# A change to a kernel

A Trainium2 kernel in raw Bass. Each change is traced through the code before it is run; then its result is given, and at the end why.

## The inputs

From the reference program:

~~~python
D_MODEL = 2048
BATCH = 1
SEQ = 512
DEPTH = 1
DEC_BATCH = 8
DEC_SEQ = 8
PAST_LEN = 4096
PAGE_SIZE = 128
D_HEAD = 128
H_SB = 4
H_DSA = 6
KV_DSA = 2
H_NSA = 6
KV_NSA = 2
G_DSA = H_DSA // KV_DSA
G_NSA = H_NSA // KV_NSA
D_MIX = (H_SB + H_DSA + H_NSA) * D_HEAD
IDX_HEADS = 4
IDX_DIM = 64
DSA_TOPK = 256
CMP_BLOCK = 32
SLC_BLOCK = 64
SLC_TOPN = 16
WINDOW = 512
NUM_BUCKETS = 32
MAX_DISTANCE = 1024
Q_BLOCK = 128
EPS = 1e-6
NEG = -1e30
POS_PAD = 1 << 30
D_IN = sum(math.prod(s) for _, s in SPLITS)
QUERY_KEYS = ('sb_q', 'sb_g', 'dsa_q', 'dsa_g', 'idx_q', 'idx_w', 'nsa_q', 'nsa_g', 'nsa_bg')
kernel_name = 'hybrid_stickbreak_dsa_nsa_step'
_drawn_inputs = setup_inputs
def setup_inputs(seed: int = 0) -> dict:
    key = jax.random.key(seed)
    ks = jax.random.split(key, 18)
    n_pages = PAST_LEN // PAGE_SIZE
    n_pool = (DEC_BATCH * n_pages * 5) // 4
    win_keep = min(WINDOW, PAST_LEN)
    nrm = jax.random.normal
    f32 = jnp.float32
    page_table = jax.random.permutation(ks[7], n_pool)[:DEC_BATCH * n_pages].reshape(DEC_BATCH, n_pages).astype(jnp.int32)
    return {
        'x_prompt': nrm(ks[0], (BATCH, SEQ, D_MODEL), f32),
        'x_sample': nrm(ks[1], (DEC_BATCH, DEC_SEQ, D_MODEL), f32),
        'cache_sb_kv': nrm(ks[2], (DEPTH, n_pool, PAGE_SIZE, 2, H_SB, D_HEAD), f32),
        'cache_dsa_kv': nrm(ks[3], (DEPTH, n_pool, PAGE_SIZE, 2, KV_DSA, D_HEAD), f32),
        'cache_dsa_idx': nrm(ks[4], (DEPTH, n_pool, PAGE_SIZE, IDX_DIM), f32),
        'cache_nsa_kv': nrm(ks[5], (DEPTH, n_pool, PAGE_SIZE, 4, KV_NSA, D_HEAD), f32),
        'state_nsa_win': nrm(ks[6], (DEPTH, DEC_BATCH, win_keep, 2, KV_NSA, D_HEAD), f32),
        'page_table': page_table,
        'w_in': nrm(ks[8], (DEPTH, D_MODEL, D_IN), f32) * D_MODEL ** -0.5,
        'w_out': nrm(ks[9], (DEPTH, D_MIX, D_MODEL), f32) * D_MIX ** -0.5,
        'norm_pre': 1.0 + 0.1 * nrm(ks[10], (DEPTH, D_MODEL), f32),
        'norm_post': 1.0 + 0.1 * nrm(ks[11], (DEPTH, D_MODEL), f32),
        'cmp_pe': 0.5 * nrm(ks[12], (DEPTH, CMP_BLOCK, 2, KV_NSA, D_HEAD), f32),
        'cmp_w1': nrm(ks[13], (DEPTH, 2, KV_NSA, CMP_BLOCK * D_HEAD, D_HEAD), f32) * (CMP_BLOCK * D_HEAD) ** -0.5,
        'cmp_w2': nrm(ks[14], (DEPTH, 2, KV_NSA, D_HEAD, D_HEAD), f32) * D_HEAD ** -0.5,
        'rel_bias': 0.5 * nrm(ks[15], (NUM_BUCKETS, H_DSA + H_NSA), f32),
    }
def setup_inputs(seed=0):
    import zlib
    import numpy as np
    out = dict(_drawn_inputs(seed))
    spreads = {}
    factors = {}
    for name, (base, spread) in spreads.items():
        noise = np.random.default_rng([zlib.crc32(name.encode()), seed]).standard_normal(out[name].shape)
        drawn = base * np.exp(spread * noise) if base else spread * noise
        out[name] = __import__('jax').numpy.asarray(drawn.astype(out[name].dtype))
    for name, factor in factors.items():
        out[name] = (out[name] * factor).astype(out[name].dtype)
    return out
~~~

## The kernel

This version passes the check below. Parts that the changes do not touch are left out, as marked.

~~~python
import math
from contextlib import ExitStack
import numpy as np
import concourse.bass as bass
# ... lines 5 to 10 stand in the diff
AX = mybir.AxisListType
P = 128
D = 2048
SEQ = 512
NB, NT = 8, 8
NS = NB * NT
PAST = 4096
NPG = PAST // P
KEYS = PAST + NT
DH = 128
NBUCK = 32
HB = 12
WIN = 512
CMPB, SLCB = 32, 64
NC = PAST // CMPB
# ... lines 26 to 32 left out
DIN = 7510
KT_IN = D // P
TOK = SEQ + NS
CH = 512
NCH = PAST // CH
PPC = CH // P
# ... lines 39 to 41 left out
NSA_Q, NSA_KC, NSA_KS, NSA_VS, NSA_KW, NSA_VW, NSA_G, NSA_BG = 4420, 5188, 5700, 5956, 6212, 6468, 6724, 7492
DMAX = PAST + NT - 1
LINE = DMAX + P
XW = SEQ + P
XL = XW + P - 1
# ... lines 47 to 64 left out
def constants():
# ... lines 66 to 93 left out
    onehot[bucket(DMAX - y), y] = 1
# ... lines 95 to 99 left out
class Scope:
# ... lines 101 to 103 left out
    def sb(self, name, shape, dt=F32):
        return self.ctx.enter_context(self.nc.sbuf_tensor(f"{self.tag}_{name}", shape, dt))
    def ps(self, name, shape, dt=F32):
        return self.ctx.enter_context(self.nc.psum_tensor(f"{self.tag}_{name}", shape, dt))
    def sem(self, name):
        self.sems.append(self.nc.alloc_semaphore(f"{self.tag}_{name}"))
        return self.sems[-1]
    def clear(self):
# ... lines 112 to 118 stand in the diff
        sq = s.sb("sq", [P, D])
        ss = s.sb("ss", [P, 5])
        rstd = s.sb("rstd", [P, 5])
        gcol = s.sb("gcol", [P, KT_IN])
        table = s.sb("table", [NBUCK, HB])
# ... lines 124 to 135 stand in the diff
        block = ctx.enter_context(nc.Block())
        rows = [P, P, P, P, NS]
        pieces = [(c, min(CH, LINE - c)) for c in range(0, LINE, CH)]
        @block.sync
        def _(sp):
            sp.dma_start(kept.consts[:], io.consts[:, 0:C_KEPT]).then_inc(consts_in, 16)
            sp.dma_start(choices[:].rearrange("p a n -> p (a n)"), io.consts[:, C_SELE:C_PM]).then_inc(choices_in, 16)
            for m in range(5):
                if m >= 2:
                    sp.wait_ge(turned, 4 * (m - 1))
                src = io.xp[m * P:(m + 1) * P, :] if m < 4 else io.xs
                sp.dma_start(x[0:rows[m], m % 2, :], src).then_inc(x_in[m % 2], 16)
                if m == 1:
# ... lines 149 to 151 left out
                    for b in range(NB):
                        to = kept.paired[:].rearrange("o (g c b q) -> o g b c q", g=NB // 2, b=2, q=PPC)[:, b // 2, b % 2]
                        sp.dma_start(to, io.page_table[b:b + 1, :].rearrange("o (c q) -> o c q", q=PPC)).then_inc(pt_in, 16)
            sp.wait_ge(line_copied, len(pieces))
            sp.dma_start(io.line, line[:]).then_inc(line_out, 16)
            sp.wait_ge(line_out, 16)
            sp.wait_ge(pt_in, 16 * (1 + NB))
        @block.gpsimd
        def _(pool):
# ... lines 161 to 166 stand in the diff
            for m in range(5):
                act.wait_ge(x_in[m % 2], 16 * (m // 2 + 1))
                if m:
                    act.wait_ge(squared, m)
                act.activation(sq[0:rows[m], :], x[0:rows[m], m % 2, :], ACT.Square,
                               accum_out=ss[0:rows[m], m:m + 1]).then_inc(squared, 1)
                act.wait_ge(scaled, m + 1)
                act.activation(rstd[0:rows[m], m:m + 1], rstd[0:rows[m], m:m + 1], ACT.Ln).then_inc(rooted, 1)
                act.wait_ge(rooted, 2 * m + 1)
                act.activation(rstd[0:rows[m], m:m + 1], rstd[0:rows[m], m:m + 1], ACT.Exp, scale=-0.5).then_inc(rooted, 1)
            for n, (c, w) in enumerate(pieces):
                act.wait_ge(line_done, n + 1)
                act.copy(line[:, c:c + w], lp[n % 2][:, 0:w]).then_inc(line_copied, 1)
        @block.tensor
        def _(pe):
            pe.wait_ge(consts_in, 16)
            for m in range(5):
                pe.wait_ge(normed, m + 1)
                for q in range(4):
                    n = 4 * m + q
                    if n >= 2:
                        pe.wait_ge(hT_written, n - 1)
                    for k in range(4):
                        last = pe.transpose(tp[n % 2][:, k, 0:rows[m]], x[0:rows[m], m % 2, (4 * q + k) * P:(4 * q + k + 1) * P],
                                            kept.ident[0:rows[m], 0:rows[m]])
                    last.then_inc(turned, 1)
            pe.wait_ge(table_in, 16)
            pe.wait_ge(onehot_in, 16)
            for n, (c, w) in enumerate(pieces):
                if n >= 2:
                    pe.wait_ge(line_copied, n - 1)
                pe.matmul(lp[n % 2][:, 0:w], table[:], onehot[:, c:c + w], start=True, stop=True).then_inc(line_done, 1)
        @block.vector
        def _(dve):
# ... lines 201 to 213 left out
            for m in range(5):
                if m < 4:
                    norm(m + 1)
                r = rows[m]
# ... lines 218 to 295 stand in the diff
    kept.q_nsa = keep.sb("q_nsa", [P, NB, 2, 64])
    kept.q_idx = keep.sb("q_idx", [P, 2, NB, 32])
    kept.k_sb = keep.sb("k_sb", [P, 4, NS])
    kept.k_dsa = keep.sb("k_dsa", [P, 2, NS])
    kept.k_slc = keep.sb("k_slc", [P, 2, NS])
    kept.k_win = keep.sb("k_win", [P, 2, NS])
    kept.k_idx = keep.sb("k_idx", [64, NS])
    kept.w_idx = keep.sb("w_idx", [P, 2])
    kept.gates = keep.sb("gates", [P, 4, 3])
def prepare(nc, io, kept):
    with ExitStack() as ctx:
# ... lines 307 to 313 stand in the diff
        for col, q in ((DSA_Q, kept.q_dsa), (NSA_Q, kept.q_nsa)):
            items += [(col + h * DH, q[:, :, h // 3, h * 8:h * 8 + 8], SCALE) for h in range(6)]
        for col, k, n in ((SB_K, kept.k_sb, 4), (DSA_K, kept.k_dsa, 2), (NSA_KS, kept.k_slc, 2), (NSA_KW, kept.k_win, 2)):
            items += [(col + h * DH, k[:, h, :], None) for h in range(n)]
# ... lines 318 to 321 left out
        def _(sp):
            sp.dma_start(new[:], io.proj[SEQ:TOK, :]).then_inc(new_in, 16)
            sp.wait_ge(zeroed, 5)
            with nc.allow_non_contiguous_dma(reason="a few numbers per row"):
                for b in range(NB):
                    rows = io.proj[SEQ + b * NT:SEQ + b * NT + NT, :]
                    sp.dma_start(kept.w_idx[b % 4 * 32:b % 4 * 32 + 32, b // 4:b // 4 + 1],
                                 rows[:, IDX_W:IDX_W + 4].rearrange("t h -> h t").unsqueeze(2)).then_inc(cols_in, 16)
                    for r in range(3):
                        sp.dma_start(kept.gates[b % 2 * 64:b % 2 * 64 + 48, b // 2, r:r + 1],
                                     rows[:, NSA_BG + 6 * r:NSA_BG + 6 * r + 6].rearrange("t h -> h t").unsqueeze(2)).then_inc(cols_in, 16)
            sp.wait_ge(cols_in, 64 * NB)
        @block.gpsimd
        def _(pool):
            for n, t in enumerate((kept.q_sb, kept.q_dsa, kept.q_nsa, kept.q_idx, kept.gates)):
# ... lines 337 to 352 stand in the diff
            for i, (_, to, scale) in enumerate(items):
                act.wait_ge(turned, i // 8 + 1)
                src = tp[i // 8][:, i % 8, :]
                if scale:
                    act.activation(to, src.rearrange("p (b t) -> p b t", t=NT), ACT.Copy, scale=scale).then_inc(copied, 1)
                else:
                    act.copy(to, src).then_inc(copied, 1)
            act.wait_ge(turned, 4)
            for j in range(2):
                src = tp[3][:, n_full - 24 + j, :].rearrange("p (b t) -> p b t", t=NT)
                for i in range(2):
                    h = 2 * j + i
# ... lines 365 to 371 stand in the diff
            cols = [c for c, _, _ in items] + idx_cols
            for i, c in enumerate(cols):
                last = pe.transpose(tp[i // 8][:, i % 8, :], new[:, c:c + DH], kept.ident[0:NS, 0:NS])
                if i % 8 == 7 or i == total - 1:
                    last.then_inc(turned, 1)
        @block.vector
        def _(dve):
            dve.wait_ge(gated, 1)
            dve.tensor_scalar(kept.gates[:], kept.gates[:], 1.0, None, ALU.add).then_inc(gated, 1)
            dve.wait_ge(gated, 2)
            dve.reciprocal(kept.gates[:], kept.gates[:]).then_inc(gated, 1)
def page_numbers(nc, io, table, first, count):
    _, pages = nc.values_load_multi_w_load_instructions(table[0:1, bass.ds(first, count)], engines=(mybir.EngineType.SP,),
# ... lines 385 to 388 left out
def load_pages(sp, pages, to, cache, col, width, sem):
    for p, page in enumerate(pages):
        src = cache[bass.ds(page, 1), :, col:col + width].rearrange("o p c -> (o p) c")
        sp.dma_start(to[:, p], src).then_inc(sem, 16)
def compress(nc, io, kept):
    with ExitStack() as ctx:
        s = Scope(nc, ctx, "cmp")
        SLOTS = 4
        CREDIT = 4 * (SLOTS - 1)
# ... lines 398 to 405 left out
        rows = [s.sb(f"rows{i}", [P, PPC, 4, DH]) for i in range(SLOTS)]
        xT = s.sb("xT", [P, 4, PAST])
        tp = [s.ps(f"tp{a}", [P, CH]) for a in range(4)]
# ... lines 409 to 413 left out
        pe_in, w_in, rows_in = s.sem("pe_in"), s.sem("w_in"), [s.sem(f"rows_in{i}") for i in range(SLOTS)]
        turned, x_copied = s.sem("turned"), [s.sem(f"x_copied{a}") for a in range(4)]
# ... lines 416 to 420 left out
        block = ctx.enter_context(nc.Block())
        @block.sync
        def _(sp):
            sp.dma_start(pe_rows, io.cmp_pe).then_inc(pe_in, 16)
            sp.dma_start(w2, io.cmp_w2.rearrange("a e f -> e a f")).then_inc(w_in, 16)
            sp.dma_start(rows[0][:], io.proj[0:SEQ, NSA_KC:NSA_KC + 512].rearrange("(m p) n -> p m n", p=P)).then_inc(rows_in[0], 64)
            for a in range(4):
                sp.dma_start(w1[:, a], io.cmp_w1[a]).then_inc(w_in, 16)
            with sp.Fori(0, NB * NCH // SLOTS) as i:
                for u in range(SLOTS):
                    if u % 2 == 0:
                        pages = page_numbers(nc, io, kept.pages, i * (SLOTS * PPC) + PPC * u, 2 * PPC)
                    sp.wait_ge(turned, i * 16 + 4 * u + 4)
                    v = (u + 1) % SLOTS
                    load_pages(sp, pages[u % 2 * PPC:(u % 2 + 1) * PPC], rows[v][:], io.nsa_cache, 0, 512, rows_in[v])
        @block.gpsimd
        def _(pool):
            pool.memset(xT[:, :, SEQ + CMPB:FEW * CMPB], 0.0).then_inc(zeroed, 1)
        def turn(pe, unit, u, filled):
            pe.wait_ge(rows_in[u], filled)
            for a in range(4):
# ... lines 442 to 444 left out
                last.then_inc(turned, 1)
# ... lines 446 to 461 left out
        def _(pe):
            pe.nop().then_inc(turned, CREDIT)
# ... lines 464 to 469 left out
            pe.wait_ge(w_in, 80)
# ... lines 471 to 493 left out
        def copy_part(eng, a, unit, at, last_mlp):
            eng.wait_ge(turned, unit * 4 + a + 1 + CREDIT)
            eng.wait_ge(hid_summed, last_mlp)
            copy = eng.copy if a % 2 else eng.tensor_copy
            copy(xT[:, a, at], tp[a][:]).then_inc(x_copied[a], 1)
        @block.vector
        def _(dve):
            for a in (0, 2):
                dve.nop().then_inc(x_copied[a], 1)
            dve.nop().then_inc(hid_summed, 1)
            dve.wait_ge(pe_turned, 1)
            dve.tensor_copy(xT[:, :, SEQ:SEQ + CMPB], tp[0][:, 0:4 * CMPB].rearrange("p (a r) -> p a r", r=CMPB)).then_inc(pe_copied, 1)
# ... lines 506 to 511 left out
            dve.nop().then_inc(out_summed, 1)
# ... lines 513 to 531 left out
        def _(act):
            act.preload_act_table_set("natural_log_exp_and_others")
            for a in (1, 3):
                act.nop().then_inc(x_copied[a], 1)
            act.nop().then_inc(out_copied, 2)
# ... lines 537 to 547 left out
            def results(n, to_k, to_v, blocks):
                act.wait_ge(out_summed, n + 2)
                act.copy(to_k, kp[:, :, 0:blocks]).then_inc(out_copied, 1)
                act.copy(to_v, vp[0:blocks]).then_inc(out_copied, 1)
            for a in (1, 3):
                copy_part(act, a, 0, slice(0, CH), 1)
# ... lines 554 to 556 left out
            def copies(b, units):
                for c in units:
                    for a in (1, 3):
                        copy_part(act, a, b * 8 + c + 1, slice(c * CH, (c + 1) * CH), b + 2)
            def keep(b):
                results(b + 1, kept.cmp_k[:, bass.ds(b, 1)].rearrange("p o k c -> p (o k) c"),
                        kept.cmp_v[:, bass.ds(b, 1)].rearrange("p o k c -> p (o k) c"), NC)
            copies(0, range(NCH))
            exps(1, NC)
            with act.Fori(0, NB - 1) as b:
# ... lines 567 to 571 left out
def index_scores(nc, io, kept):
    with ExitStack() as ctx:
        s = Scope(nc, ctx, "idx")
        rows = s.sb("rows", [P, NB, PPC, 64])
        kT = [s.sb(f"kT{i}", [P, 2, P]) for i in range(2)]
        relu = [s.sb(f"relu{g}", [P, CH]) for g in range(2)]
        tp = [s.ps(f"tp{i}", [P, 2, P]) for i in range(2)]
        sp_ = [s.ps(f"sc{g}", [P, CH]) for g in range(2)]
        total = s.ps("total", [NS, CH])
# ... lines 581 to 586 stand in the diff
        @block.sync
        def _(sp):
            with sp.Fori(0, NCH) as c:
                for b in range(NB):
                    if b % 2 == 0:
                        pages = pair_pages(nc, io, kept, b // 2, c)
                    sp.wait_ge(turned, c * NB + b + 1)
                    load_pages(sp, pages[b % 2 * PPC:(b % 2 + 1) * PPC], rows[:, b], io.idx_cache, 0, 64, rows_in[b])
        @block.tensor
        def _(pe):
            pe.nop().then_inc(turned, NB)
            pe.nop().then_inc(multiplied, 2)
            def product(b, n):
                g, r = divmod(b, 4)
                pe.wait_ge(copied_by[b % 2], n + 2)
                for half in range(2):
                    to = sp_[g][32 * r:32 * r + 32, :].rearrange("p (q a k) -> p a q k", a=2, k=P)[:, half]
                    last = pe.matmul(to, kept.q_idx[:, half, b, :], kT[b % 2][:], start=(half == 0), stop=(half == 1),
                                     tile_position=(0, 32 * r), skip_group_check=True)
                last.then_inc(multiplied, 1)
            def add_up(g, c):
                pe.wait_ge(weighted, c * 2 + g + 3)
                pe.matmul(total[:], seli[g], relu[g][:], start=(g == 0), stop=(g == 1)).then_inc(summed, 1)
            with pe.Fori(0, NCH) as c:
                for b in range(NB):
                    pe.wait_ge(rows_in[b], c * 64 + 64)
                    pe.wait_ge(copied_by[b % 2], c * 4 + (b // 2 + 1))
                    for q in range(2):
                        last = pe.transpose(tp[b % 2][:, q, :], rows[:, b, 2 * q:2 * q + 2, :].rearrange("p a d -> p (a d)"), kept.ident)
                    last.then_inc(turned, 1)
# ... lines 617 to 634 left out
            for g in range(2):
                pe.wait_ge(weighted, NCH * 2 + g + 3)
                pe.matmul(total[:, 0:NT], seli[g], relu[g][:, 0:NT], start=(g == 0), stop=(g == 1)).then_inc(summed, 1)
        def copy_keys(eng, n, b):
            eng.wait_ge(turned, n + 1 + NB)
            eng.wait_ge(multiplied, n + 1)
            copy = eng.copy if b % 2 else eng.tensor_copy
            copy(kT[b % 2][:], tp[b % 2][:]).then_inc(copied_by[b % 2], 1)
        @block.vector
        def _(dve):
            dve.nop().then_inc(even_copied, 1)
            dve.nop().then_inc(weighted, 2)
            def weigh(g, c, width):
                dve.wait_ge(multiplied, c * NB + 4 * g + 4 + 2)
                dve.wait_ge(summed, c * 2 + g + 1)
                dve.tensor_scalar(relu[g][:, 0:width], sp_[g][:, 0:width], 0.0, kept.w_idx[:, g:g + 1], ALU.max, ALU.mult).then_inc(weighted, 1)
            with dve.Fori(0, NCH) as c:
# ... lines 652 to 656 left out
                weigh(1, c, CH)
            weigh(0, NCH, NT)
            weigh(1, NCH, NT)
            dve.wait_ge(summed, 2 * NCH + 2 + 2)
# ... lines 661 to 666 stand in the diff
            with act.Fori(0, NCH) as c:
                for b in range(1, NB, 2):
# ... lines 669 to 674 stand in the diff
    stride = P // per
    nch = 1 if state is not None else NCH
    past = nch * CH
    width = heads * DH
    items = per * heads
    SLOTS = 2 if stick or nch == 1 else 4
    per_bank = CH // width
    with ExitStack() as ctx:
        s = Scope(nc, ctx, tag)
        if stick:
            k_rows = [s.sb(f"k_rows{i}", [P, per, PPC, width]) for i in range(SLOTS)]
            v_rows = [s.sb(f"v_rows{i}", [P, per, PPC, width]) for i in range(SLOTS)]
        else:
            rows = [s.sb(f"rows{i}", [P, per, PPC, 2 * width]) for i in range(SLOTS)]
            k_rows = [r[:, :, :, 0:width] for r in rows]
            v_rows = [r[:, :, :, width:] for r in rows]
        q_now = s.sb("q_now", [P, per, heads, stride])
        v_new = (v_rows if stick else rows)[SLOTS - 1][0:NT].rearrange("p b m c -> p (b m c)")[:, 0:NB * width].rearrange("p (b c) -> p b c", b=NB)
# ... lines 693 to 698 left out
        acc = s.sb("acc", [P, groups, width])
# ... lines 700 to 713 left out
        tp = [s.ps(f"tp{i}", [P, CH]) for i in range(2)]
# ... lines 715 to 730 left out
        block = ctx.enter_context(nc.Block())
        def each_group(eng, body, unroll=False):
# ... lines 733 to 745 left out
        def _(sp):
            sp.dma_start(v_new, io.proj[SEQ:TOK, proj_v:proj_v + width].rearrange("(b t) c -> t b c", t=NT)).then_inc(small_in, 16)
# ... lines 748 to 771 left out
        def _(pool):
            if not stick:
                pool.memset(bias[:], 0.0).then_inc(zeroed, 1)
            pool.memset(prob_new[:], 0.0).then_inc(zeroed, 1)
            def stage(g):
                pool.wait_ge(scored, g * nch * items + 2)
                pool.tensor_copy(q_now[:], q[:, bass.ds(g * per, per)]).then_inc(staged, 1)
                if select is not None:
                    pool.tensor_copy(sel_now[:], select[:, bass.ds(g * P, P)]).then_inc(staged, 1)
            each_group(pool, stage)
        @block.tensor
        def _(pe):
# ... lines 784 to 797 left out
            def score(g, c, j):
                n = c + g * nch
                b, h = divmod(j, heads)
                to = sc[parity(g, c)]
# ... lines 802 to 818 left out
            def values(g, c):
                n = c + g * nch
                i, filled = slot(g, c)
                at = parity(g, c)
# ... lines 823 to 850 left out
            for g in range(groups):
                at = g % per_bank * width
# ... lines 853 to 878 left out
        def _(act):
# ... lines 880 to 907 left out
            def exps(g, c):
                n = c + g * nch
                act.wait_ge(maxed, n + 2)
                at = parity(g, c)
# ... lines 912 to 914 left out
            def soften(g, c, part):
                n = c + g * nch
                at = parity(g, c)
# ... lines 918 to 945 left out
        def _(dve):
# ... lines 947 to 984 left out
            def limit(g, c):
                n = c + g * nch
                at = parity(g, c)
# ... lines 988 to 997 left out
            def sum_back(g, c):
                n = c + g * nch
                at = parity(g, c)
# ... lines 1001 to 1016 left out
            def add_up(g, c):
                n = c + g * nch
                dve.wait_ge(v_used, (n + 1 + SLOTS) * per)
                to = acc[:, bass.ds(g, 1), :].rearrange("p o c -> p (o c)")
# ... lines 1021 to 1035 left out
            def group(g):
                for c in range(nch):
# ... lines 1038 to 1043 left out
                    else:
                        first = (g * nch + c) * 2
# ... lines 1046 to 1083 left out
            for g in range(groups):
                for h in range(heads):
# ... lines 1086 to 1089 left out
                    to = kept.oTs[:, head0 + h * each:head0 + (h + 1) * each, g * per * NT:(g + 1) * per * NT].rearrange("p j (b t) -> p b j t", t=NT)
# ... lines 1091 to 1103 left out
def cmp_sample(nc, io, kept):
    with ExitStack() as ctx:
# ... lines 1106 to 1115 left out
        tp = s.ps("tp", [P, 4, P])
        ov = s.ps("ov", [P, 4, P])
        zeroed, bias_in, scored, step, exped, normed, gate_done, imp_summed, turned, copied, out_summed, out_done = (
            s.sem(n) for n in ("zeroed", "bias_in", "scored", "step", "exped", "normed", "gate_done", "imp_summed", "turned",
                               "copied", "out_summed", "out_done"))
        block = ctx.enter_context(nc.Block())
        @block.gpsimd
        def _(pool):
            pool.memset(bias[:], 0.0).then_inc(zeroed, 1)
        @block.sync
        def _(sp):
            sp.wait_ge(zeroed, 1)
            for b in range(2):
                for t in range(NT):
                    sp.dma_start(bias[b * 64 + t:b * 64 + t + 41:8, :], io.line[6:12, NT - 1 - t:NT - 1 - t + PAST]).then_inc(bias_in, 16)
# ... lines 1131 to 1154 left out
        def _(act):
            act.wait_ge(step, 2)
            for g in range(4):
                last = act.activation(prob[:, g, :], prob[:, g, :], ACT.Exp, bias=nmax[:, g:g + 1], accum_out=sums[:, g:g + 1])
            last.then_inc(exped, 1)
            act.wait_ge(turned, 1)
            act.copy(pT[:], tp[:]).then_inc(copied, 1)
# ... lines 1162 to 1203 left out
def prompt_prepare(nc, io, kept, keep):
    kept.qT = keep.sb("qT", [P, 16, SEQ])
    kept.kT = keep.sb("kT", [P, 10, SEQ])
    kept.v = keep.sb("v", [P, 4, 10 * DH])
    kept.bias = keep.sb("bias", [P, HB, XW])
    kept.dropp = keep.sb("dropp", [P, 4, SEQ], BF16)
    kept.pgates = keep.sb("pgates", [P, 4, 18])
    kept.pmask = keep.sb("pmask", [P, C_END - C_PM])
    with ExitStack() as ctx:
        s = Scope(nc, ctx, "pp")
        rows = [s.sb(f"rows{i}", [P, 4, 2 * DH]) for i in range(3)]
# ... lines 1215 to 1220 left out
        tp = [s.ps(f"tp{i}", [P, SEQ]) for i in range(4)]
# ... lines 1222 to 1228 left out
        turned, copied_a, copied_d, gated, biased = s.sem("turned"), s.sem("copied_a"), s.sem("copied_d"), s.sem("gated"), s.sem("biased")
        scored, rectified, weighted, top_step, dropped, idx_copied = (s.sem("scored"), s.sem("rectified"), s.sem("weighted"), s.sem("top_step"), s.sem("dropped"), s.sem("idx_copied"))
        block = ctx.enter_context(nc.Block())
# ... lines 1232 to 1234 left out
        def _(sp):
            for i, col in enumerate(pairs):
                if i >= 3:
                    sp.wait_ge(turned, 2 * (i - 2))
                width = 2 * DH if i < len(pairs) - 1 else DH
                sp.dma_start(rows[i % 3][:, :, 0:width], io.proj[0:SEQ, col:col + width].rearrange("(m p) n -> p m n", p=P)).then_inc(rows_in[i % 3], 16)
            sp.wait_ge(v_in, 16 * 4)
            sp.wait_ge(small_in, 32)
        @block.gpsimd
        def _(pool):
            with nc.allow_non_contiguous_dma(reason="a few numbers per row"):
                pool.dma_start(iw[:], io.proj[0:SEQ, IDX_W:IDX_W + 4].rearrange("(m p) n -> p m n", p=P)).then_inc(small_in, 16)
                pool.dma_start(kept.pgates[:], io.proj[0:SEQ, NSA_BG:NSA_BG + 18].rearrange("(m p) n -> p m n", p=P)).then_inc(small_in, 16)
        @block.scalar
        def _(act):
            act.preload_act_table_set("natural_log_exp_and_others")
            act.dma_start(kept.pmask[:], io.consts[:, C_PM:C_END]).then_inc(mask_in, 16)
            src = bass.AP(io.lines.tensor, P - 1, [[HB * XL - 1, P], [XL, HB], [1, XW]])
# ... lines 1253 to 1271 left out
        def _(pe):
            for n in range(n_items):
                i, j = divmod(n, 2)
                if j == 0:
                    pe.wait_ge(rows_in[i % 3], 16 * (i // 3 + 1))
                if n >= 4:
                    pe.wait_ge(copied_a if n % 2 else copied_d, (n - 4) // 2 + 1)
                for m in range(4):
                    last = pe.transpose(tp[n % 4][:, m * P:(m + 1) * P], rows[i % 3][:, m, j * DH:(j + 1) * DH], kept.ident)
                last.then_inc(turned, 1)
            pe.wait_ge(idx_copied, 5)
            for u, (i, h) in enumerate(idx_units):
                w = (i + 1) * P
                if u >= 2:
                    pe.wait_ge(rectified, u - 1)
                pe.matmul(sc[u % 2][:, 0:w], iq[:, h, i * P:(i + 1) * P], ik[:, 0:w], start=True, stop=True).then_inc(scored, 1)
        @block.vector
        def _(dve):
# ... lines 1290 to 1295 left out
            for n in range(2 * n_full, n_items):
                j = n - 2 * n_full
                dve.wait_ge(turned, n + 1)
                for half in range(2 if j < 2 else 1):
                    to = iq[:, 2 * j + half, :] if j < 2 else ik[:]
# ... lines 1301 to 1331 left out
        self.bias, self.gate, self.first, self.last = bias, gate, first, last
# ... lines 1333 to 1338 left out
        self.sem, self.n = sem, 0
# ... lines 1340 to 1343 left out
def prompt_attention(nc, io, kept, keep):
# ... lines 1345 to 1361 left out
    with ExitStack() as ctx:
# ... lines 1363 to 1368 left out
        tp = [s.ps(f"tp{i}", [P, 4, P]) for i in range(2)]
# ... lines 1370 to 1372 left out
        turned, copied, multiplied, out_done = s.sem("turned"), [s.sem("copied_even"), s.sem("copied_odd")], s.sem("multiplied"), s.sem("out_done")
        soft_act, soft_dve, small = s.sem("soft_act"), s.sem("soft_dve"), s.sem("small")
        block = ctx.enter_context(nc.Block())
# ... lines 1376 to 1383 left out
        def _(pe):
# ... lines 1385 to 1408 left out
            def product(x):
# ... lines 1410 to 1412 left out
                to = ov[x.out % 2][:, x.tile, :]
# ... lines 1414 to 1428 left out
        def copy(eng, x):
            eng.wait_ge(turned, x.u + 1)
            if x.u >= 2:
                eng.wait_ge(multiplied, x.u - 1)
            do = eng.copy if x.u % 2 else eng.tensor_copy
            n = 1 if x.kind == "cmp" else x.tile + 1
            rows = x.blocks if x.kind == "cmp" else P
            do(pT[x.u % 2][0:rows, 0:n, :], tp[x.u % 2][0:rows, 0:n, :]).then_inc(copied[x.u % 2], 1)
# ... lines 1437 to 1543 left out
def finish(nc, io, kept, keep):
    with ExitStack() as ctx:
# ... lines 1546 to 1553 left out
        tp = [s.ps(f"tp{i}", [P, 4, P]) for i in range(2)]
        yp = [s.ps(f"yp{i}", [P, CH]) for i in range(4)]
        w_in = [s.sem(f"w_in{c}") for c in range(4)]
        gain_in, gate_in, x_in = s.sem("gain_in"), s.sem("gate_in"), s.sem("x_in")
        sig_exp, sig_step, gate_ready, turned, gated = s.sem("sig_exp"), s.sem("sig_step"), s.sem("gate_ready"), s.sem("turned"), s.sem("gated")
        projected, squared, moved, var, rooted, scaled, summed, stored = (
            s.sem(n) for n in ("projected", "squared", "moved", "var", "rooted", "scaled", "summed", "stored"))
        block = ctx.enter_context(nc.Block())
        rows = [P, P, P, P, NS]
# ... lines 1563 to 1566 left out
        def _(sp):
            for m in range(5):
                if m:
                    sp.wait_ge(turned, 4 * m)
                r = slice(first_rows[m], first_rows[m] + rows[m])
                sp.dma_start(gate[0:rows[m], 0:512], io.proj[r, SB_G:SB_G + 512]).then_inc(gate_in, 16)
                sp.dma_start(gate[0:rows[m], 512:1280], io.proj[r, DSA_G:DSA_G + 768]).then_inc(gate_in, 16)
                sp.dma_start(gate[0:rows[m], 1280:2048], io.proj[r, NSA_G:NSA_G + 768]).then_inc(gate_in, 16)
            sp.wait_ge(turned, 20)
            for m in range(5):
                if m:
                    sp.wait_ge(summed, m)
                sp.dma_start(x[0:rows[m], :], io.xp[m * P:(m + 1) * P, :] if m < 4 else io.xs).then_inc(x_in, 16)
        @block.gpsimd
        def _(pool):
            for m in range(5):
                pool.wait_ge(summed, m + 1)
                pool.dma_start(io.y_p[m * P:(m + 1) * P, :] if m < 4 else io.y_s, y[0:rows[m], :]).then_inc(stored, 16)
            pool.wait_ge(stored, 80)
        @block.scalar
        def _(act):
            act.preload_act_table_set("natural_log_exp_and_others")
            src = io.w_out.rearrange("(h p) n -> p h n", p=P)
            for c in range(4):
                act.dma_start(w[:, :, c * CH:(c + 1) * CH], src[:, :, c * CH:(c + 1) * CH]).then_inc(w_in[c], 16)
            act.dma_start(gain[:], io.norm_post.to_broadcast([P, D])).then_inc(gain_in, 16)
# ... lines 1593 to 1615 left out
        def _(pe):
            for m in range(5):
                pe.wait_ge(gate_ready, m + 1)
                for q in range(4):
# ... lines 1620 to 1624 left out
                    last.then_inc(turned, 1)
            pe.wait_ge(gated, 20)
            for m in range(5):
                for c in range(4):
                    k = 4 * m + c
                    pe.wait_ge(w_in[c], 16)
# ... lines 1631 to 1636 left out
        def _(dve):
            for m in range(5):
# ... lines 1639 to 1641 left out
                for q in range(4):
                    n = 4 * m + q
                    dve.wait_ge(turned, n + 1)
                    o = heads_at(m, 4 * q, 4)
                    dve.tensor_tensor(o, o, tp[n % 2][:, :, 0:r], ALU.mult).then_inc(gated, 1)
            dve.wait_ge(gain_in, 16)
            for m in range(5):
# ... lines 1649 to 1664 left out
                dve.tensor_tensor(y[0:r, :], y[0:r, :], x[0:r, :], ALU.add).then_inc(summed, 1)
def program(nc, io):
    with ExitStack() as ctx:
        s = Scope(nc, ctx, "kept")
        kept = Kept()
        kept.consts = s.sb("consts", [P, C_KEPT])
        kept.ident = kept.consts[:, C_ID:C_ID + P]
        kept.sel_e = s.sb("sel_e", [P, 4 * P], BF16)
        kept.sel_d = s.sb("sel_d", [NS, 4 * P], BF16)
# ... lines 1674 to 1682 stand in the diff
        with ExitStack() as sample_ctx:
            sample = Scope(nc, sample_ctx, "kept")
            place_queries(kept, sample)
            kept.drop_blk = sample.sb("drop_blk", [P, NSB], BF16)
            with nc.sbuf_tensor("cmp_k", [P, NB, 2, NC], F32) as kept.cmp_k, nc.sbuf_tensor("cmp_v", [P, NB, 2, DH], F32) as kept.cmp_v:
# ... lines 1688 to 1691 left out
            with nc.sbuf_tensor("scores", [NS, KEYS], F32) as kept.scores:
# ... lines 1693 to 1697 left out
        kept.oT = s.sb("oT", [P, 16, SEQ])
# ... lines 1699 to 1703 left out
_INS = ['x_prompt', 'x_sample', 'cache_sb_kv', 'cache_dsa_kv', 'cache_dsa_idx', 'cache_nsa_kv', 'state_nsa_win', 'page_table',
        'w_in', 'w_out', 'norm_pre', 'norm_post', 'cmp_pe', 'cmp_w1', 'cmp_w2', 'rel_bias']
_OUTS = [(1, SEQ, D), (NB, NT, D), (1, 1, SEQ, 2, 4, DH), (1, NB, NT, 2, 4, DH), (1, 1, SEQ, 2, 2, DH), (1, NB, NT, 2, 2, DH),
         (1, 1, SEQ, 64), (1, NB, NT, 64), (1, 1, SEQ, 4, 2, DH), (1, NB, NT, 4, 2, DH),
         (1, 1, WIN, 2, 2, DH), (1, NB, WIN, 2, 2, DH)]
def describe(nc, shapes):
    def inp(name, shape, dt=F32):
        return nc.dram_tensor(f"in_{name}_dram", shape, dt, kind="ExternalInput").ap()
    a = {n: inp(n, *shapes[n]) for n in _INS}
    io = Io()
    io.consts = inp("constants", [P, C_END])
    io.onehot = inp("onehot", [NBUCK, LINE])
    io.xp = a['x_prompt'].rearrange("a s d -> (a s) d")
    io.xs = a['x_sample'].rearrange("b t d -> (b t) d")
    io.sb_cache = a['cache_sb_kv'].rearrange("l n p a h d -> (l n) p (a h d)")
    io.dsa_cache = a['cache_dsa_kv'].rearrange("l n p a h d -> (l n) p (a h d)")
    io.idx_cache = a['cache_dsa_idx'].rearrange("l n p d -> (l n) p d")
    io.nsa_cache = a['cache_nsa_kv'].rearrange("l n p a h d -> (l n) p (a h d)")
    io.win_state = a['state_nsa_win'].rearrange("l b w a h d -> (l b) w (a h d)")
    io.page_table = a['page_table']
    io.w_in = a['w_in'].rearrange("l k n -> (l k) n")
    io.w_out = a['w_out'].rearrange("l k n -> (l k) n")
    io.norm_pre = a['norm_pre'].rearrange("l d -> (l d)")
    io.norm_post = a['norm_post']
    io.cmp_pe = a['cmp_pe'].rearrange("l r p k d -> (l r) (p k d)")
    io.cmp_w1 = a['cmp_w1'].rearrange("l p k (r d) e -> (l p k) d r e", d=DH)
    io.cmp_w2 = a['cmp_w2'].rearrange("l p k e f -> (l p k) e f")
    io.rel_bias = a['rel_bias']
    io.line = nc.dram_tensor("bias_line", [HB, LINE], F32).ap()
    io.lines = nc.dram_tensor("bias_lines", [P, HB, XL], F32).ap()
    io.proj = nc.dram_tensor("proj", [TOK, DIN], F32).ap()
    outs = [nc.dram_tensor(f"out_{i}_dram", shape, F32, kind="ExternalOutput").ap() for i, shape in enumerate(_OUTS)]
    io.y_p = outs[0].rearrange("a s d -> (a s) d")
    io.y_s = outs[1].rearrange("b t d -> (b t) d")
    io.new_rows = []
    for n, (col, width) in enumerate(((SB_K, 1024), (DSA_K, 512), (IDX_K, 64), (NSA_KC, 1024))):
        flat = "l b s d -> (l b s) d" if width == 64 else "l b s a h d -> (l b s) (a h d)"
        io.new_rows.append((outs[2 + 2 * n].rearrange(flat), outs[3 + 2 * n].rearrange(flat), col, width))
    io.win_p = outs[10].rearrange("l b s a h d -> (l b s) (a h d)")
    io.win_s = outs[11].rearrange("l b s a h d -> (l b) s (a h d)")
    io.n_pool = shapes['cache_sb_kv'][0][1]
# ... lines 1745 to 1758 left out
~~~

## The check

Each version is built for the chip and then run in the instruction-level simulator with its race detector on. The run must end, and the outputs must be finite and agree with the reference within bounds. A version can fail by a data race, a semaphore race, a deadlock, NaN or inf, wrong values, a read of memory that it has not written, or a refusal by the build. The simulator fills memory that was never written with NaN and refuses most reads of bytes that still belong to an earlier tile.

## Change 1, to the kernel above

~~~diff
--- before.py
+++ after.py
@@ -5,6 +5,7 @@
 from concourse import mybir
 F32 = mybir.dt.float32
 BF16 = mybir.dt.bfloat16
+F32R = mybir.dt.float32r
 I32 = mybir.dt.int32
 ALU = mybir.AluOpType
 ACT = mybir.ActivationFunctionType
@@ -112,7 +113,7 @@
         if self.sems:
             self.nc.clear_and_free_semaphores(self.sems)
             self.nc.all_engine_barrier()
-def setup_and_norm(nc, io, kept, hT):
+def setup_and_norm(nc, io, kept, h_hi, h_lo):
     with ExitStack() as ctx:
         s = Scope(nc, ctx, "norm")
         x = s.sb("x", [P, 2, D])
@@ -124,12 +125,13 @@
         choices = s.sb("choices", [P, 2, 4 * P])
         onehot = s.sb("onehot", [NBUCK, LINE])
         line = s.sb("line", [HB, LINE])
+        hT = [s.sb(f"hT{i}", [P, 4, P]) for i in range(2)]
         tp = [s.ps(f"tp{i}", [P, 4, P]) for i in range(2)]
         lp = [s.ps(f"lp{i}", [HB, CH]) for i in range(2)]
         consts_in, gain_in, table_in, onehot_in = s.sem("consts_in"), s.sem("gain_in"), s.sem("table_in"), s.sem("onehot_in")
         x_in = [s.sem(f"x_in{i}") for i in range(2)]
         squared, rooted, scaled, normed = s.sem("squared"), s.sem("rooted"), s.sem("scaled"), s.sem("normed")
-        turned, hT_written = s.sem("turned"), s.sem("hT_written")
+        turned, hT_written, hi_made, lo_made = s.sem("turned"), s.sem("hT_written"), s.sem("hi_made"), s.sem("lo_made")
         line_done, line_copied, line_out = s.sem("line_done"), s.sem("line_copied"), s.sem("line_out")
         choices_in = s.sem("choices_in")
         bf_ready, pt_in = s.sem("bf_ready"), s.sem("pt_in")
@@ -161,6 +163,14 @@
             with nc.allow_non_contiguous_dma(reason="a small column"):
                 pool.dma_start(gcol[:], io.norm_pre.rearrange("(k p) -> p k", p=P)).then_inc(gain_in, 16)
             pool.wait_ge(gain_in, 16)
+            for m in range(5):
+                for q in range(4):
+                    n = 4 * m + q
+                    at = (slice(None), slice(4 * q, 4 * q + 4), slice(m * P, m * P + rows[m]))
+                    pool.wait_ge(hT_written, n + 1)
+                    pool.tensor_copy(h_hi[at], hT[n % 2][:, :, 0:rows[m]]).then_inc(hi_made, 1)
+                    pool.wait_ge(hi_made, n + 1)
+                    pool.tensor_tensor(h_lo[at], hT[n % 2][:, :, 0:rows[m]], h_hi[at], ALU.subtract).then_inc(lo_made, 1)
         @block.scalar
         def _(act):
             act.preload_act_table_set("natural_log_exp_and_others")
@@ -218,78 +228,106 @@
                 for q in range(4):
                     n = 4 * m + q
                     dve.wait_ge(turned, n + 1)
-                    dve.tensor_tensor(hT[:, 4 * q:4 * q + 4, m * P:m * P + r], tp[n % 2][:, :, 0:r],
+                    if n >= 2:
+                        dve.wait_ge(lo_made, n - 1)
+                    dve.tensor_tensor(hT[n % 2][:, :, 0:r], tp[n % 2][:, :, 0:r],
                                       gcol[:, 4 * q:4 * q + 4].unsqueeze(2).to_broadcast([P, 4, r]), ALU.mult).then_inc(hT_written, 1)
-def project_in(nc, io, hT):
+def project_in(nc, io, h_hi, h_lo):
     with ExitStack() as ctx:
         s = Scope(nc, ctx, "proj")
-        w = [s.sb(f"w{i}", [P, KT_IN, CH]) for i in range(2)]
+        Q = KT_IN // 4
+        w = [s.sb(f"w{q}", [P, Q, CH]) for q in range(4)]
+        w_hi = [s.sb(f"w_hi{q}", [P, Q, CH], F32R) for q in range(4)]
+        w_lo = [s.sb(f"w_lo{q}", [P, Q, CH], F32R) for q in range(4)]
         out = [s.sb(f"out{i}", [P, 5, CH]) for i in range(2)]
         acc = [s.ps(f"acc{m}", [P, CH]) for m in range(5)]
-        w_in = [s.sem(f"w_in{i}") for i in range(2)]
-        w_used, summed, copied = s.sem("w_used"), s.sem("summed"), s.sem("copied")
+        w_in = [s.sem(f"w_in{q}") for q in range(4)]
+        hi_made, lo_made, w_used, summed, copied = (s.sem(n) for n in ("hi_made", "lo_made", "w_used", "summed", "copied"))
         out_stored = [s.sem(f"out_stored{i}") for i in range(2)]
+        state_copied = s.sem("state_copied")
         block = ctx.enter_context(nc.Block())
         rows = [P, P, P, P, NS]
-        CREDIT = 5 + 1
         whole = DIN // CH
         tail = DIN - whole * CH
         assert whole % 2 == 0
-        def load_w(sp, u, col, width):
-            src = io.w_in.rearrange("(k p) n -> p k n", p=P)
-            for q in range(4):
-                sp.dma_start(w[u][:, 4 * q:4 * q + 4, 0:width], src[:, 4 * q:4 * q + 4, col]).then_inc(w_in[u], 16)
         @block.sync
         def _(sp):
-            with sp.Fori(0, whole // 2) as i:
-                for u in range(2):
-                    sp.wait_ge(summed, i * 10 + 5 * u + 1)
-                    load_w(sp, u, bass.ds((i * 2 + u) * CH, CH), CH)
-            sp.wait_ge(summed, 5 * whole + 1)
-            load_w(sp, 0, slice(whole * CH, DIN), tail)
+            def load(q, k, col, width):
+                sp.wait_ge(lo_made, k + 1)
+                sp.dma_start(w[q][:, :, 0:width], io.w_in[q * Q * P:(q + 1) * Q * P, col].rearrange("(k p) n -> p k n", p=P)).then_inc(w_in[q], 16)
+            with sp.Fori(0, whole) as n:
+                for q in range(4):
+                    load(q, n * 4 + q, bass.ds(n * CH, CH), CH)
+            for q in range(4):
+                load(q, whole * 4 + q, slice(whole * CH, DIN), tail)
+            sp.dma_start(io.win_s[:, 0:WIN - NT, :], io.win_state[:, NT:WIN, :]).then_inc(state_copied, 16)
+            sp.wait_ge(state_copied, 16)
+        @block.vector
+        def _(dve):
+            def split(q, n, width):
+                dve.wait_ge(w_in[q], n * 16 + 16)
+                dve.wait_ge(w_used, n * 4 + q + 1)
+                dve.tensor_copy(w_hi[q][:, :, 0:width], w[q][:, :, 0:width]).then_inc(hi_made, 1)
+            with dve.Fori(0, whole) as n:
+                for q in range(4):
+                    split(q, n, CH)
+            for q in range(4):
+                split(q, whole, tail)
+        @block.gpsimd
+        def _(pool):
+            pool.nop().then_inc(lo_made, 4)
+            def rest(q, n, width):
+                pool.wait_ge(hi_made, n * 4 + q + 1)
+                pool.wait_ge(w_used, n * 4 + q + 1)
+                pool.tensor_tensor(w_lo[q][:, :, 0:width], w[q][:, :, 0:width], w_hi[q][:, :, 0:width], ALU.subtract).then_inc(lo_made, 1)
+            with pool.Fori(0, whole) as n:
+                for q in range(4):
+                    rest(q, n, CH)
+            for q in range(4):
+                rest(q, whole, tail)
         @block.tensor
         def _(pe):
-            pe.nop().then_inc(summed, CREDIT)
-            def chunk(u, fills, n_waits, width):
-                pe.wait_ge(w_in[u], fills)
-                for m in range(5):
-                    pe.wait_ge(copied, n_waits + m)
-                    for k in range(KT_IN):
-                        last = pe.matmul(acc[m][0:rows[m], 0:width], hT[:, k, m * P:m * P + rows[m]], w[u][:, k, 0:width],
-                                         start=(k == 0), stop=(k == KT_IN - 1))
-                    last.then_inc(summed, 1)
-            with pe.Fori(0, whole // 2) as i:
-                for u in range(2):
-                    chunk(u, i * 64 + 64, i * 10 + 5 * u + 2, CH)
-            chunk(0, 64 * (whole // 2 + 1), 5 * whole + 2, tail)
-        def evacuate(eng, m, u, summed_by, stored_by, width):
-            eng.wait_ge(summed, summed_by)
-            eng.wait_ge(out_stored[u], stored_by)
-            copy = eng.copy if eng is nc.scalar else eng.tensor_copy
-            copy(out[u][0:rows[m], m, 0:width], acc[m][0:rows[m], 0:width]).then_inc(copied, 1)
-        @block.vector
-        def _(dve):
-            dve.nop().then_inc(copied, CREDIT)
-            with dve.Fori(0, whole // 2) as i:
-                for u in range(2):
+            pe.nop().then_inc(w_used, 4)
+            def chunk(n, width):
+                for q in range(4):
+                    pe.wait_ge(lo_made, n * 4 + q + 5)
                     for m in range(5):
-                        evacuate(dve, m, u, i * 10 + 5 * u + m + 1 + CREDIT, i * 32 + 16, CH)
-            for m in range(5):
-                evacuate(dve, m, 0, 5 * whole + m + 1 + CREDIT, 32 * (whole // 2) + 16, tail)
+                        if q == 0:
+                            pe.wait_ge(copied, n * 5 + m + 1)
+                        to, r = acc[m][0:rows[m], 0:width], slice(m * P, m * P + rows[m])
+                        for k in range(Q):
+                            kk = q * Q + k
+                            pe.matmul(to, h_hi[:, kk, r], w_hi[q][:, k, 0:width], start=(kk == 0), stop=False)
+                            pe.matmul(to, h_lo[:, kk, r], w_hi[q][:, k, 0:width], start=False, stop=False)
+                            last = pe.matmul(to, h_hi[:, kk, r], w_lo[q][:, k, 0:width], start=False, stop=(kk == KT_IN - 1))
+                        if q == 3:
+                            last.then_inc(summed, 1)
+                        elif m == 4:
+                            last.then_inc(w_used, 1)
+                pe.nop().then_inc(w_used, 1)
+            with pe.Fori(0, whole) as n:
+                chunk(n, CH)
+            chunk(whole, tail)
         @block.scalar
         def _(act):
+            act.nop().then_inc(copied, 5)
             for u in range(2):
-                act.nop().then_inc(out_stored[u], 16)
-            def store(u, col, width, copied_by):
-                act.wait_ge(copied, copied_by)
+                act.nop().then_inc(out_stored[u], 32)
+            def store(u, n, fills, col, width):
+                for m in range(5):
+                    act.wait_ge(summed, n * 5 + m + 1)
+                    if m == 0:
+                        act.wait_ge(out_stored[u], fills * 32 + 32)
+                    act.copy(out[u][0:rows[m], m, 0:width], acc[m][0:rows[m], 0:width]).then_inc(copied, 1)
+                act.wait_ge(copied, n * 5 + 10)
                 act.dma_start(io.proj[0:SEQ, col].rearrange("(m p) n -> p m n", p=P), out[u][:, 0:4, 0:width]).then_inc(out_stored[u], 16)
                 act.dma_start(io.proj[SEQ:TOK, col], out[u][0:NS, 4, 0:width]).then_inc(out_stored[u], 16)
             with act.Fori(0, whole // 2) as i:
                 for u in range(2):
-                    store(u, bass.ds((i * 2 + u) * CH, CH), CH, i * 10 + 5 * u + 5 + CREDIT)
-            store(0, slice(whole * CH, DIN), tail, 5 * whole + 5 + CREDIT)
-            act.wait_ge(out_stored[0], 32 * (whole // 2 + 1) + 16)
-            act.wait_ge(out_stored[1], 32 * (whole // 2) + 16)
+                    store(u, i * 2 + u, i, bass.ds((i * 2 + u) * CH, CH), CH)
+            store(0, whole, whole // 2, slice(whole * CH, DIN), tail)
+            act.wait_ge(out_stored[0], 32 * (whole // 2 + 2))
+            act.wait_ge(out_stored[1], 32 * (whole // 2 + 1))
 def place_queries(kept, keep):
     kept.q_sb = keep.sb("q_sb", [P, NB, 4, 32])
     kept.q_dsa = keep.sb("q_dsa", [P, NB, 2, 64])
@@ -307,7 +345,7 @@
         s = Scope(nc, ctx, "prep")
         new = s.sb("new", [NS, DIN])
         tp = [s.ps(f"tp{i}", [P, 8, NS]) for i in range(4)]
-        new_in, copies_out, cols_in = s.sem("new_in"), s.sem("copies_out"), s.sem("cols_in")
+        new_in, cols_in = s.sem("new_in"), s.sem("cols_in")
         zeroed, turned, copied, gated = s.sem("zeroed"), s.sem("turned"), s.sem("copied"), s.sem("gated")
         block = ctx.enter_context(nc.Block())
         items = [(SB_Q + h * DH, kept.q_sb[:, :, h, h * 8:h * 8 + 8], SCALE) for h in range(4)]
@@ -337,16 +375,6 @@
                 pool.memset(t[:], 0.0).then_inc(zeroed, 1)
         @block.scalar
         def _(act):
-            n = 0
-            for to_p, to_s, col, width in io.new_rows:
-                act.dma_start(to_p, io.proj[0:SEQ, col:col + width]).then_inc(copies_out, 16)
-                act.dma_start(to_s, io.proj[SEQ:TOK, col:col + width]).then_inc(copies_out, 16)
-                n += 2
-            act.dma_start(io.win_p, io.proj[0:SEQ, NSA_KW:NSA_KW + 512]).then_inc(copies_out, 16)
-            act.dma_start(io.win_s[:, WIN - NT:WIN, :], io.proj[SEQ:TOK, NSA_KW:NSA_KW + 512].rearrange("(b t) n -> b t n", t=NT)).then_inc(copies_out, 16)
-            act.dma_start(io.win_s[:, 0:WIN - NT, :], io.win_state[:, NT:WIN, :]).then_inc(copies_out, 16)
-            first = DMAX - SEQ - (P - 1)
-            act.dma_start(io.lines, io.line[:, first:first + XL].unsqueeze(0).to_broadcast([P, HB, XL])).then_inc(copies_out, 16)
             act.wait_ge(cols_in, 64 * NB)
             act.activation(kept.gates[:], kept.gates[:], ACT.Exp, scale=-1.0).then_inc(gated, 1)
             act.wait_ge(zeroed, 5)
@@ -365,7 +393,6 @@
                     for half in range(2):
                         act.copy(kept.q_idx[64 * half:64 * half + 64, half, :, h * 8:h * 8 + 8], src[64 * i:64 * i + 64]).then_inc(copied, 1)
             act.copy(kept.k_idx[:], tp[3][0:64, n_full - 24 + 2, :]).then_inc(copied, 1)
-            act.wait_ge(copies_out, 16 * (n + 4))
         @block.tensor
         def _(pe):
             pe.wait_ge(new_in, 16)
@@ -581,6 +608,7 @@
         rows_in = [s.sem(f"rows_in{b}") for b in range(NB)]
         turned, even_copied, odd_copied, multiplied = s.sem("turned"), s.sem("even_copied"), s.sem("odd_copied"), s.sem("multiplied")
         weighted, summed, total_copied, masked = s.sem("weighted"), s.sem("summed"), s.sem("total_copied"), s.sem("masked")
+        copies_out = s.sem("copies_out")
         copied_by = (even_copied, odd_copied)
         block = ctx.enter_context(nc.Block())
         seli = [kept.consts[:, C_SELI + g * NS:C_SELI + (g + 1) * NS] for g in range(2)]
@@ -661,6 +689,15 @@
             dve.tensor_tensor(kept.scores[:, PAST:KEYS], total[:, 0:NT], kept.consts[0:NS, C_NM:C_NM + NT], ALU.add).then_inc(masked, 1)
         @block.scalar
         def _(act):
+            n = 0
+            for to_p, to_s, col, width in io.new_rows:
+                act.dma_start(to_p, io.proj[0:SEQ, col:col + width]).then_inc(copies_out, 16)
+                act.dma_start(to_s, io.proj[SEQ:TOK, col:col + width]).then_inc(copies_out, 16)
+                n += 2
+            act.dma_start(io.win_p, io.proj[0:SEQ, NSA_KW:NSA_KW + 512]).then_inc(copies_out, 16)
+            act.dma_start(io.win_s[:, WIN - NT:WIN, :], io.proj[SEQ:TOK, NSA_KW:NSA_KW + 512].rearrange("(b t) n -> b t n", t=NT)).then_inc(copies_out, 16)
+            first = DMAX - SEQ - (P - 1)
+            act.dma_start(io.lines, io.line[:, first:first + XL].unsqueeze(0).to_broadcast([P, HB, XL])).then_inc(copies_out, 16)
             act.nop().then_inc(odd_copied, 1)
             act.nop().then_inc(summed, 2)
             act.nop().then_inc(total_copied, 1)
@@ -669,6 +706,7 @@
                     copy_keys(act, c * NB + b, b)
                 act.wait_ge(summed, c * 2 + 4)
                 act.copy(kept.scores[:, bass.ds(c * CH, CH)], total[:]).then_inc(total_copied, 1)
+            act.wait_ge(copies_out, 16 * (n + 3))
 def stream(nc, io, kept, tag, *, cache, col, proj_v, heads, per, q, k_new, select=None, dropped_keys=None, bias_rows=None,
            bias_first=0, mask_last=None, head0, state=None, gate=None, add=False, stick=False):
     groups = NB // per
@@ -1674,9 +1712,9 @@
         kept.ident_b = s.sb("ident_b", [P, P], BF16)
         kept.pages = s.sb("pages", [1, NB * NPG], I32)
         kept.paired = s.sb("paired", [1, NB * NPG], I32)
-        with nc.sbuf_tensor("hT", [P, KT_IN, TOK], F32) as hT:
-            setup_and_norm(nc, io, kept, hT)
-            project_in(nc, io, hT)
+        with nc.sbuf_tensor("h_hi", [P, KT_IN, TOK], F32R) as h_hi, nc.sbuf_tensor("h_lo", [P, KT_IN, TOK], F32R) as h_lo:
+            setup_and_norm(nc, io, kept, h_hi, h_lo)
+            project_in(nc, io, h_hi, h_lo)
         kept.cmp_kp = s.sb("cmp_kp", [P, 2, 16])
         kept.cmp_vp = s.sb("cmp_vp", [16, 2, DH])
         kept.oTs = s.sb("oTs", [P, 16, NS])
~~~

### Trace

1. The hunks, in order.
- `F32R` is added as a dtype name.
- `setup_and_norm` takes `h_hi, h_lo`. `hT` becomes two SBUF slots [P,4,P], with new semaphores `hi_made` and `lo_made`.
- The Pool block there copies each slot to `h_hi` and writes the remainder to `h_lo`. DVE now writes `hT[n % 2]`.
- `project_in` is rewritten. It has four quarter buffers for each of `w`, `w_hi` and `w_lo`, two `out` slots and five `acc` banks. DVE splits, Pool subtracts, PE runs three products per k, and ACT evacuates and stores. SP loads and also copies part of `win_s`.
- `prepare` loses its ten output copies, the `lines` copy, the state copy and `copies_out`.
- `index_scores` gains `copies_out`, eleven ACT DMAs and a final wait.
- `program` allocates `h_hi` and `h_lo` in place of `hT`.

2. Space. `h_hi` and `h_lo` are 16*576*4 = 36,864 bytes each, 73,728 together. In `project_in`, `w`, `w_hi` and `w_lo` take 12 * 8,192 = 98,304 and `out` takes 2 * 10,240 = 20,480. The sum is 192,512 bytes (188 KiB) against about 208 KiB usable. The printed kept tensors add about 4 KiB besides `consts`, whose width `C_KEPT` is left out. The total cannot be formed, and nothing printed brings it to the limit. In PSUM, `acc` uses 5 banks, and the norm block keeps its 4.

3. Norm slots: can DVE overwrite `hT[0]` while Pool reads it? At n=2 DVE waits `lo_made >= 1`, which is the subtraction of item 0. That subtraction came after `pool.wait_ge(hi_made, 1)`, so the copy of item 0 has also finished. At n=19 DVE waits 18, which is item 17 in the same slot. Pool waits `hT_written >= n+1`, 20 at the end. PE's wait `hT_written >= n-1` still guards `tp`, because DVE still reads `tp` in the instruction that increments. The Pool read of `h_hi[at]` follows its own `hi_made` wait. m=4 gives columns 512 to 576, all inside TOK. All of `h_hi` and `h_lo` is written: 16 k-tiles by 576 columns.

4. Could the norm block deadlock? Pool needs only `gain_in`, its own DMA, its own `hi_made`, and `hT_written`. DVE needs `lo_made` from items already handed over. No cycle appears in the printed lines. GpSimd touches SBUF only, so the PSUM rule is kept.

5. Loads in `project_in`. `lo_made` starts at 4. Load k waits `lo_made >= k+1`. For k=4 (n=1, q=0) that is 5, reached when `rest(0,0)` ends. `rest` follows `hi_made >= 1`, so both readers of `w[0]` have ended. For k=59, the last, it waits 60 = 4 + 56, the end of `rest` on k=55. `w_in[q]` has one load in flight at a time, and DVE waits 16(n+1).

6. PE reads. It waits `lo_made >= 4n+q+5`. For k=0 that is 5, the first real increment. For k=59 it is 64. `rest` k follows `hi_made >= k+1`, so `w_hi` is covered too.

7. Accumulators and stores. `copied` starts at 5 and PE waits 5n+m+1. For n=1, m=0 that is 6, after ACT's first copy. ACT waits `summed >= 5n+m+1`, where `summed` comes from the q=3 matmul of that m. The store waits `copied >= 5n+10`, that is 5 plus all copies of chunks 0..n. `out_stored[0]` gets 32 + 8*32 = 288, and the last wait is 32*9 = 288. `out_stored[1]` gets 32 + 7*32 = 256 against 32*8. Fill i waits 32i+32, so both earlier DMAs have landed. With n=14, u=0 and fills=7 the tail waits 256, which is right. The tail is 7510-7168 = 342 columns. The bank of each `acc[m]` gets one start, at kk=0, and one stop.

8. Who frees the weight slots? `w_used` starts at 4 and DVE waits `w_used >= 4n+q+1`. In chunk 0, the m=4 matmuls of q=0, 1 and 2 raise it to 5, 6 and 7. The q=3 matmuls carry `summed` instead, and the eighth unit comes from `pe.nop().then_inc(w_used, 1)`. `split(3,1)` waits for 8 and then writes `w_hi[3]`. `rest(3,1)` waits for 8 and writes `w_lo[3]`.

9. Does that nop follow the completion of the q=3 matmuls? The Trainium skill's page on PSUM says a nop belongs to the sequencer, which waits only for earlier instructions to be dispatched. A trailing nop's increment is therefore no completion signal. After the nop the count may stand at 8 while the m=4, q=3 matmuls still stream `w_hi[3]` and `w_lo[3]`.

10. Does another wait cover it? `split(3,1)` also waits `w_in[3] >= 32`. That load was released by `lo_made >= 8`, the end of `rest(3,0)`, which runs before or alongside PE's use. Neither DVE nor Pool waits on `summed` or `copied`. `rest(3,1)` adds only `hi_made >= 8`, from DVE itself. No printed line orders the last reads of quarter 3 against the next writes. The same holds at each of the 14 boundaries; the one before the tail writes only 342 columns.

11. Can the nop's unit also be taken for another? The q=3 section is 60 matmuls, and the TensorE page in the Trainium skill gives a queue 64 deep. The nop may then fire before the last q=2 matmul completes, and `w_used >= 7` could be met one matmul early. That is a semaphore ambiguity from the same cause, rarer than step 10.

12. Moved copies. Eight DMAs plus three make 11, and n=8 gives 16*(8+3) = 176. The sources `proj` and `line` were finished in earlier blocks. `io.lines` is first read, in the printed lines, by `prompt_prepare`; the call order is partly left out. The state rows 0..WIN-NT of `win_s` are disjoint from the rows `index_scores` writes. `state_copied` is waited to 16. `prepare` drops `copies_out` with its wait.

13. Precision. hi*hi + lo*hi + hi*lo drops only lo*lo, if the copy into F32R rounds. The Trainium skill does not say how F32R rounds, so neither wrong values nor a refusal can be shown from the lines.

14. Weighing. Counts, credits and tails close everywhere except the nop release. The first fault forecast is a data race on `w_hi[3]` (and `w_lo[3]`) between PE's last reads of chunk 0 and the DVE/Pool writes of chunk 1. The semaphore reading of step 11 comes next, then F32R precision. The remaining doubt is whether the detector treats a PE nop as following the matmuls before it.

Verdict before the run: it fails with a data race (chance of passing: 42 in 100).

### Result

The version failed with a semaphore race.

~~~text
SemaphoreRace: PE (I-879) increments semaphore 106:proj_w_used from 7 to 8 and is not ordered after DVE (I-526)'s wait for it >= 5, which can be met by PE (I-689) (incremented it to 5) and also by this update: on hardware the wait may pass after either.
~~~

## Trying a fix

Steps 9 and 11 found it: I-879 is the trailing `pe.nop()` taking `proj_w_used` from 7 to 8, I-526 is DVE's wait for 5, and I-689 the matmul that raises it to 5. The nop needs a completion wait on chunk `n`'s last matmul.

~~~diff
--- before.py
+++ after.py
@@ -305,4 +305,5 @@
                         elif m == 4:
                             last.then_inc(w_used, 1)
+                pe.wait_ge(summed, n * 5 + 5)
                 pe.nop().then_inc(w_used, 1)
             with pe.Fori(0, whole) as n:
~~~

`summed` has no credit and gains five per chunk, so `n * 5 + 5` is met only by the m=4, q=3 matmul. The nop then follows every earlier matmul, which closes both the ambiguous count and the data race of step 10. No cycle arises: PE waits on its own issued matmuls, and all counts and tiles stay as they were. What remains is a fault that this one hid, above all the precision of `F32R`. Chance of passing: 80 in 100.

The patched version passed the check.

The pass confirms the wait before the nop as a cure; the patched version was not run on a chip. No run tested the data race of step 10 alone, but the added wait orders quarter 3's last reads before its next writes by DVE and Pool. It gives up overlap at each chunk's end: PE issues no matmul of chunk `n + 1` until the last matmul of chunk `n` has completed. Nothing else of the change is lost.

## Why change 1 failed

The deciding rule is that of the PSUM page in the Trainium skill: a nop is a sequencer instruction and waits only until earlier matmuls are dispatched. An increment that a wait did not count is safe when it is ordered after the wait or after the counted increments; this one was ordered after neither.

Before the change, every unit that freed a weight slot was `last.then_inc(summed, 1)` on a matmul, beyond a credit given once at the start.

A chip could be harmed (not run). The named pair is unlikely there: q=1 to q=3 put 180 matmuls between, against a queue 64 deep. But the nop can release `w_hi[3]` and `w_lo[3]` while q=3 matmuls still read them.

The trace in hindsight. Steps 8 to 11 found the faulty nop, and step 11 even named "a semaphore ambiguity". The error is in steps 11 and 14. Step 11 used the 64-deep queue to confine the ambiguity to `w_used >= 7`, and step 14 then ranked the memory race first.

By the order rule alone, the nop is placed after no matmul's completion, so its unit can serve `>= 5`, `>= 6` or `>= 7`. The printed PE waits before the nop in chunk 0, `lo_made >= 5` to `8` and `copied >= 1` to `5`, do not wait for any matmul either. DVE's `>= 5` stands before the wait for 8 that guards quarter 3, and the semaphore fault was the one reported.

Step 13's F32R doubt did not stop the patched version in the simulator.

To carry over. When a PE nop increments a semaphore that matmuls also increment, treat its unit as available to every wait on that semaphore, unless the nop is ordered after that wait or after the increments that the wait counts. Check the lowest such wait before ranking the buffer race behind it.
